# A change to a kernel

A Trainium2 kernel in Tile for eight cores. Each change is traced through the code before it is run; then its result is given, and at the end why.

## The inputs

From the reference program:

~~~python
D_MODEL = 1024
BATCH = 1
SEQ = 512
DEPTH = 2
CHUNK = 64
N_HEADS_DN = 8
HEAD_DIM_DN = 128
KEY_WIDTH = N_HEADS_DN * HEAD_DIM_DN
SHORT_CONV = 4
CONV_CH = D_MODEL
DW_WIDTH = 31
D_FF = 2816
IN_COLS = 4 * KEY_WIDTH + 2 * N_HEADS_DN + 2 * CONV_CH + 2 * D_MODEL
EPS = 1e-6
kernel_name = 'hybrid_gdn_conformer_macaron_trunk'
_drawn_inputs = setup_float32
def setup_float32(seed: int = 0) -> dict:
    key = jax.random.key(0)
    ks = jax.random.split(key, 24)
    def nrm(k, shape, scale):
        return jax.random.normal(k, shape, jnp.float32) * scale
    def gain(k, shape):
        return 1.0 + 0.02 * jax.random.normal(k, shape, jnp.float32)
    dt = jnp.exp(jax.random.uniform(ks[9], (DEPTH, N_HEADS_DN), jnp.float32,
                                    minval=float(np.log(1e-3)), maxval=float(np.log(1e-1))))
    return {
        'x': nrm(ks[0], (BATCH, SEQ, D_MODEL), 1.0),
        'ffn1_norm': gain(ks[1], (DEPTH, D_MODEL)),
        'ffn1_w_gate': nrm(ks[2], (DEPTH, D_MODEL, D_FF), D_MODEL ** -0.5),
        'ffn1_w_up': nrm(ks[3], (DEPTH, D_MODEL, D_FF), D_MODEL ** -0.5),
        'ffn1_w_down': nrm(ks[4], (DEPTH, D_FF, D_MODEL), D_FF ** -0.5),
        'mix_norm': gain(ks[5], (DEPTH, D_MODEL)),
        'w_in': nrm(ks[6], (DEPTH, D_MODEL, IN_COLS), D_MODEL ** -0.5),
        'qkv_conv_w': nrm(ks[7], (DEPTH, SHORT_CONV, 3 * KEY_WIDTH), SHORT_CONV ** -0.5),
        'a_log': jnp.log(jax.random.uniform(ks[8], (DEPTH, N_HEADS_DN), jnp.float32,
                                            minval=1.0, maxval=16.0)),
        'dt_bias': dt + jnp.log(-jnp.expm1(-dt)),
        'head_norm': gain(ks[10], (DEPTH, HEAD_DIM_DN)),
        'w_a_out': nrm(ks[11], (DEPTH, KEY_WIDTH, D_MODEL), KEY_WIDTH ** -0.5),
        'dw_conv_w': nrm(ks[12], (DEPTH, DW_WIDTH, CONV_CH), DW_WIDTH ** -0.5),
        'dw_conv_b': nrm(ks[13], (DEPTH, CONV_CH), 0.02),
        'conv_norm': gain(ks[14], (DEPTH, CONV_CH)),
        'w_b_out': nrm(ks[15], (DEPTH, CONV_CH, D_MODEL), CONV_CH ** -0.5),
        'w_o': nrm(ks[16], (DEPTH, D_MODEL, D_MODEL), D_MODEL ** -0.5),
        'ffn2_norm': gain(ks[17], (DEPTH, D_MODEL)),
        'ffn2_w_gate': nrm(ks[18], (DEPTH, D_MODEL, D_FF), D_MODEL ** -0.5),
        'ffn2_w_up': nrm(ks[19], (DEPTH, D_MODEL, D_FF), D_MODEL ** -0.5),
        'ffn2_w_down': nrm(ks[20], (DEPTH, D_FF, D_MODEL), D_FF ** -0.5),
        'final_norm': gain(ks[21], (D_MODEL,)),
    }
def setup_float32(seed=0):
    import zlib
    import numpy as np
    out = dict(_drawn_inputs(seed))
    spreads = {}
    factors = {'ffn1_norm': 4.189,
     'mix_norm': 3.152,
     'head_norm': 24.451,
     'dw_conv_b': 11.435,
     'conv_norm': 36.358,
     'ffn2_norm': 15.62,
     'final_norm': 20.375}
    for name, (base, spread) in spreads.items():
        noise = np.random.default_rng([zlib.crc32(name.encode()), seed]).standard_normal(out[name].shape)
        drawn = base * np.exp(spread * noise) if base else spread * noise
        out[name] = __import__('jax').numpy.asarray(drawn.astype(out[name].dtype))
    for name, factor in factors.items():
        out[name] = (out[name] * factor).astype(out[name].dtype)
    return out
def setup_inputs():
    return {k: jnp.asarray(v).astype(jnp.bfloat16) for k, v in setup_float32(0).items()}
~~~

## The kernel

This version passes the check below. Parts that the changes do not touch are left out, as marked.

~~~python
import collections
import heapq
import random
import einops
import ml_dtypes
import numpy as np
from concourse import bass, mybir
BF = mybir.dt.bfloat16
F32 = mybir.dt.float32
FR = mybir.dt.float32r
I32 = mybir.dt.int32
ACT = mybir.ActivationFunctionType
OP = mybir.AluOpType
GROUPS = [list(range(8))]
EPS = 1e-6
D = 1024
NL = 2
NB = 4
TB = 128
TO = TB // 8
FF = 352
FT = [(0, 128), (128, 128), (256, 96)]
NLEV = 7
VT = 4
PSB = 8
LAT = {("PE", "ACT"): 0.21, ("PE", "DVE"): 0.21, ("DVE", "PE"): 0.2, ("ACT", "PE"): 0.22, ("POOL", "PE"): 0.25,
       ("DVE", "ACT"): 0.15, ("DVE", "DVE"): 0.135, ("ACT", "DVE"): 0.17, ("ACT", "ACT"): 0.15, ("POOL", "DVE"): 0.1,
       ("POOL", "ACT"): 0.1, ("POOL", "POOL"): 0.11, ("DVE", "POOL"): 0.17, ("ACT", "POOL"): 0.19}
TICK = 3.41333
TICK0 = -1.69
SERVES = {"Exp": (0,), "Tanh": (0, 18), "Silu": (18,), "Softplus": (24,)}
LOAD = 1.29
CORES = ("core_a", "core_b", "hbm")
# ... lines 34 to 49 left out
class _Ref:
    def __init__(self, tile, ops, arr, plo, phi, fshape=None):
        self.tile, self.ops, self.arr, self.plo, self.phi = tile, ops, arr, plo, phi
        self.fshape = fshape
    def _with(self, op, arr, plo=None, phi=None):
        return _Ref(self.tile, self.ops + (op,), arr, self.plo if plo is None else plo, self.phi if phi is None else phi)
    def __getitem__(self, idx):
        if not isinstance(idx, tuple):
            idx = (idx,)
        lo, hi = self.plo, self.phi
        p = idx[0]
        if isinstance(p, slice):
            a, b, _ = p.indices(hi - lo)
            lo, hi = lo + a, lo + b
        arr = self.arr[(slice(None),) + tuple(idx[1:])]
        return self._with(lambda x: x[idx], arr, lo, hi)
    def rearrange(self, pat, **kw):
        return self._with(lambda x: x.rearrange(pat, **kw), einops.rearrange(self.arr, pat, **kw))
    def unsqueeze(self, i):
        return self._with(lambda x: x.unsqueeze(i), np.expand_dims(self.arr, i))
    def to_broadcast(self, shape):
        return self._with(lambda x: x.to_broadcast(shape), np.broadcast_to(self.arr, (1,) + tuple(shape[1:])))
    def bitcast(self, dt):
        return self._with(lambda x: x.bitcast(dt), self.arr)
    @property
    def n(self):
        return int(self.arr.size)
    def mask(self):
        m = np.zeros(self.tile.n, np.uint8)
        m[self.arr.ravel()] = 1
        return int.from_bytes(np.packbits(m).tobytes(), "big")
    def get(self):
        x = self.tile.get()
        for op in self.ops:
            x = op(x)
        return x
class _Tile(_Ref):
    def __init__(self, pool, shape, dt, name, tag=None, bufs=1, psum=False):
        n = int(np.prod(shape[1:]))
        self.n_, self.dt, self.psum, self.pool = n, dt, psum, pool
        self.shape, self.name, self.tag, self.bufs = shape, name, tag, bufs
        self.real, self.hist, self.users, self.left = None, [], set(), 0
        self.alive = False
        super().__init__(self, (), np.arange(n).reshape([1] + list(shape[1:])), 0, shape[0])
    @property
    def n(self):
        return self.n_
    def get(self):
        if self.real is None:
            kw = dict(name=self.name)
            if self.tag:
                kw.update(tag=self.tag)
                if self.bufs:
                    kw.update(bufs=self.bufs)
            self.real = self.pool.tile(self.shape, self.dt, **kw)
        return self.real
class _Op:
    def __init__(self, eng, emit, dur, lat):
        self.eng, self.emits, self.dur, self.lat = eng, [emit], dur, lat
        self.preds, self.succs, self.dma = {}, [], 0.0
        self.inst, self.tiles, self.prio, self.start, self.fin = None, set(), 0.0, 0.0, 0.0
        self.blk, self.manual, self.alt = 0, [], None
        self.cols, self.key, self.func = 0, None, None
class _Recorder:
    ENGS = ("PE", "DVE", "ACT", "POOL", "SP")
    def __init__(self, tc, nc):
        self.tc, self.nc, self.ops, self.open_mm = tc, nc, [], None
        self.blk, self.key = 0, None
    def touch(self, op, ref, write):
        t = ref.tile
        m = ref.mask()
        for (o, om, lo, hi, w) in t.hist:
            if o is not op and (write or w) and lo < ref.phi and ref.plo < hi and om & m:
                op.preds[o] = op.preds.get(o, False) or w
        if write:
            t.hist = [h for h in t.hist if not (h[1] | m == m and ref.plo <= h[2] and h[3] <= ref.phi)]
        t.hist.append((op, m, ref.plo, ref.phi, write))
        t.users.add(op)
        op.tiles.add(t)
    def add(self, eng, emit, dur, reads, writes, lat=0.1):
        op = _Op(eng, emit, dur, lat)
        op.blk, op.key = self.blk, self.key
        for r in reads:
            self.touch(op, r, False)
        for w in writes:
            self.touch(op, w, True)
        self.ops.append(op)
        return op
# ... lines 138 to 154 left out
    def call(self, eng, real, fn, args, kw):
        refs = [a for a in args if isinstance(a, _Ref)]
        out = kw.get("out", args[0] if args else None)
        writes = [out] if isinstance(out, _Ref) else []
        if isinstance(kw.get("accum_out"), _Ref):
            writes.append(kw["accum_out"])
        reads = [r for r in refs + [v for v in kw.values() if isinstance(v, _Ref)] if not any(r is w for w in writes)]
        def res(v):
            return v.get() if isinstance(v, _Ref) else v
        def emit():
            return getattr(real, fn)(*[res(a) for a in args], **{k: res(v) for k, v in kw.items()})
# ... lines 166 to 171 left out
        if eng == "PE":
            n = out.n
            f32 = any(r.tile.dt in (F32, FR) for r in reads)
            cols = max(n, 34) + (256 if f32 else 2)
            d = cols / 2150.0
            grp = self.open_mm
            stop = kw.get("stop", True)
            if grp is not None and grp[1].tile is out.tile and grp[2] < 8:
                op = grp[0]
# ... lines 181 to 183 left out
                for r in reads:
                    self.touch(op, r, False)
                self.touch(op, out, True)
                grp[2] += 1
            else:
# ... lines 189 to 202 left out
        return op
    def flex(self, out, in_, scale=None, only=None):
        nc = self.nc
        def get(v):
            return v.get() if isinstance(v, _Ref) else v
        def on_act():
            kw = {} if scale is None else {"scale": get(scale)}
            return nc.scalar.activation(out.get(), in_.get(), ACT.Copy, **kw)
        def on_dve():
            if scale is None:
                return nc.vector.tensor_copy(out.get(), in_.get())
            return nc.vector.tensor_scalar(out.get(), in_.get(), get(scale), None, op0=OP.mult)
        reads = [in_] + ([scale] if isinstance(scale, _Ref) else [])
        da = self.cost("ACT", "activation", out, reads)
        dv = self.cost("DVE", "tensor_copy", out, reads)
        if isinstance(scale, _Ref):
            da += 0.093
        if only == "ACT":
            return self.add("ACT", on_act, da, reads, [out], 0.14)
        op = self.add("DVE", on_dve, dv, reads, [out], 0.14)
        op.alt = {"DVE": (on_dve, dv), "ACT": (on_act, da)}
        return op
    def engine(self, eng, real):
        rec = self
        class E:
            def __getattr__(self, fn):
                return lambda *a, **kw: rec.call(eng, real, fn, a, kw)
        return E()
    def link(self):
        ops = self.ops
        for i, o in enumerate(ops):
            o.idx = i
            for p in o.preds:
                p.succs.append(o)
        for o in reversed(ops):
            o.path = max([s.path for s in o.succs], default=0.0) + (o.dur if not o.dma else o.dlat + o.dma + 0.35) + o.lat
    def schedule(self, weight):
# ... lines 240 to 259 left out
        def post(o):
            o.on = o.eng
            for e in (o.alt or (o.eng,)):
                ready[e].append(o)
# ... lines 264 to 267 left out
        def slots_ok(o):
            for t in o.tiles:
                if t.tag and not t.alive:
                    key = id(t.pool), t.tag
                    if free.setdefault(key, t.bufs or PSB) <= 0:
                        return False
                    if free[key] == 1:
# ... lines 275 to 277 left out
                        if q[0] is not t:
                            return False
            return True
        def bank_ok(o, e):
            for t in o.banks:
                if t.last and t.last[0] != e and t.last[1] + LAT.get((t.last[0], e), 0.2) > now + 1e-9:
                    return False
            return True
        while left:
            while done_q and done_q[0][0] <= now + 1e-9:
# ... lines 288 to 293 left out
            for e in self.ENGS:
# ... lines 295 to 315 left out
                for t in o.tiles:
                    if t.tag and not t.alive:
                        t.alive = True
                        free[id(t.pool), t.tag] -= 1
                if o.func and e == "ACT" and table not in SERVES[o.func]:
                    table = SERVES[o.func][0]
                    dur += LOAD
                if e == "PE":
                    todo, at = float(o.cols), now
                    while True:
                        while at >= tick + TICK - 1e-9:
                            full = cols >= 3060
# ... lines 328 to 352 left out
                left -= 1
                progress = True
                heapq.heappush(done_q, (o.fin, o.idx, o))
                for s in o.succs:
# ... lines 357 to 380 left out
    def best(self, trials):
# ... lines 382 to 385 left out
        for i in range(trials):
# ... lines 387 to 393 left out
            self.pen = pen = rng.choice((0.0, 1.0, 2.0, 4.0)) if i < trials // 2 else win[2][2]
            got = self.schedule(lambda o: lead * (NB - 1 - o.blk) + bias.get(o.key or "", 0.0))
            if self.debug:
                print(i, round(lead, 2), round(got[0], 2), round(win[0], 2))
# ... lines 398 to 400 left out
    def emit(self):
# ... lines 402 to 404 left out
        with self.tc.manual_schedule():
            for o, _, e in order:
# ... lines 407 to 411 left out
                for m in o.manual:
                    self.tc.add_manual_dep(o.inst.ins, m.inst.ins.name, mybir.DependencyInfo(mybir.DependencyClass.Sync, mybir.DependencyReason.DATA), reason="bulk load throttle")
def _tables():
# ... lines 415 to 420 left out
    for lev in range(NLEV):
# ... lines 422 to 425 left out
        masks.append(full.reshape(128, -1, 2, s)[:, :, 1].reshape(128, 64))
    ones = np.ones((128, 128), np.float32)
    small = np.concatenate([ident, ones] + masks + [np.tile(np.eye(TO, dtype=np.float32), (8, 64 // TO))], axis=1).astype(ml_dtypes.bfloat16)
    return np.concatenate([u, neg, pos, ident, ones], axis=1), small
def kernel(tc, ins, outs):
    nc = tc.nc
# ... lines 432 to 437 left out
    with contextlib.ExitStack() as st:
        def sb(name, bufs=1):
            return st.enter_context(tc.sbuf_pool(name=name, bufs=bufs))
        cp, wp, rp, kp = sb("const"), sb("weights"), sb("recv"), sb("work")
        psp = st.enter_context(tc.psum_pool(name="ps", bufs=8))
        _emit(tc, nc, ins, out, pid, tab, cp, wp, rp, kp, psp, nsem)
def _emit(tc, nc, ins, out, pid, tab, cp, wp, rp, kp, psp, nsem):
    rec = _Recorder(tc, nc)
    V, S, G, P, SP = (rec.engine(e, r) for e, r in (("DVE", nc.vector), ("ACT", nc.scalar), ("POOL", nc.gpsimd), ("PE", nc.tensor), ("SP", nc.sync)))
    def mm(shape, dt=F32):
        return _Tile(psp, shape, dt, "ps", "ps", None, True)
    gd = mm
    def wk(name, shape, dt=BF, bufs=4):
        return _Tile(kp, shape, dt, name, name, bufs)
    def act(o, i, f, **kw):
        return S.activation(o, i, f, **kw)
    def bc(ap, shape):
        return ap.to_broadcast(shape)
    xg = [[_Tile(rp, [128, 8, TO, 8], BF, f"xg{b}_{i}") for i in range(2)] for b in range(NB)]
    pr = [_Tile(rp, [128, 8, 8, TO], BF, f"pr{b}") for b in range(NB)]
    og = [_Tile(rp, [128, 8, TB], BF, f"og{b}") for b in range(NB)]
    cg = [_Tile(rp, [128, 8, 8, TO], BF, f"cg{b}") for b in range(NB)]
    ca = [_Tile(rp, [128, 8, TO], BF, f"ca{b}") for b in range(NB)]
    mgr = [_Tile(rp, [128, 8, TO], F32, f"mgr{b}") for b in range(NB)]
    shared = [t[:] for L in (*xg, pr, og, cg, ca, mgr) for t in L]
    shared = [t.get() for t in shared]
    with tc.collective(replica_groups=GROUPS, shared_outs=shared, sems=nsem) as cc:
        xin = ins["x"]
        tabs = _Tile(cp, [128, 5 * 128], F32, "tabs")
        tabs_b = _Tile(cp, [128, 6, 128], BF, "tabs_b")
        Ut, negm, posm, onesf = tabs[:, 0:128], tabs[:, 128:256], tabs[:, 256:384], tabs[:, 512:640]
        ident, ones, identf = tabs_b[:, 0, :], tabs_b[:, 1, :], tabs[:, 384:512]
        prow = _Tile(kp, [128, 2, 128], BF, "prow")
        V.memset(prow[:], 0.0)
        wz = _Tile(kp, [128, 512], BF, "wz")
        V.memset(wz[:], 0.0)
        pz = mm([128, 512])
        for i in range(8):
            rec.open_mm = None
            P.matmul(pz[:], wz[:, 0:128], wz[:], start=True, stop=True)
        warm = _Tile(kp, [128, 1], F32, "warm")
        V.memset(warm[:], 0.0)
        act(warm[:], warm[:], ACT.Exp)
        tb3 = tab[1][:, :].rearrange("p (a b) -> p a b", b=128)
        ldx = [_Tile(kp, [128, 1024], BF, "xnat", "fpt", 4) for b in range(NB)]
        def load_x(b):
            SP.dma_start(out=ldx[b][:], in_=xin[0, b * TB:(b + 1) * TB, :])
        load_x(0)
        SP.dma_start(out=tabs_b[:, 0:2, :], in_=tb3[:, 0:2, :])
        SP.dma_start(out=prow[0:16, 0, :], in_=ins["ffn1_norm"][:, :].flatten().rearrange("(a b) -> a b", b=128))
        bulk = []
        def ld(dst, src, throttle=True, depth=2, slow=1.0):
            o = SP.dma_start(out=dst, in_=src)
            o.dma *= slow
            if throttle and len(bulk) >= depth:
                o.preds[bulk[-depth]] = True
                o.manual.append(bulk[-depth])
            if throttle:
                bulk.append(o)
        wgu = {}
        wdn = {}
        def load_gu(l, w, th=True):
            t = _Tile(wp, [128, 2, 8, FF], BF, "wgu", "wgu", 2)
            for i, n in enumerate(("gate", "up")):
                src = ins[f"ffn{w}_w_{n}"][l].rearrange("(k p) f -> p k f", p=128)
                for h in range(2):
                    ld(t[:, i, 4 * h:4 * h + 4, :], src[:, 4 * h:4 * h + 4, :], th)
            wgu[l, w] = t
        def load_dn(l, w, th=True):
            t = _Tile(wp, [128, 3, 1024], BF, "wdn", "wdn", 2)
            src = ins[f"ffn{w}_w_down"][l]
            for k in range(2):
                ld(t[:, k, :], src[k * 128:k * 128 + 128, :], th)
            ld(t[0:96, 2, :], src[256:352, :], th)
            wdn[l, w] = t
        wgs = [_Tile(wp, [128, 8, 130], BF, f"wg{i}") for i in range(2)]
        win, wab, wya, wyb, wo = {}, {}, {}, {}, {}
        def load_mix1(l):
            t = _Tile(wp, [128, 7, 8, 128], BF, "win", "win", 1)
            t2 = wgs[l % 2]
            src = ins["w_in"][l].rearrange("(k p) f -> p k f", p=128)
            for j in range(2):
                SP.dma_start(out=t2[:, :, 128 + j:129 + j], in_=src[:, :, bass.ds(pid + 4096 + 8 * j, 1)]).dma = 0.45
            for seg in range(8):
                if seg == 4 and l == 0:
                    load_small()
                off = seg * 1024 if seg < 4 else 4112 + (seg - 4) * 1024
                for h in range(2):
                    dst = t2[:, 4 * h:4 * h + 4, 0:128] if seg == 3 else t[:, seg - (seg > 3), 4 * h:4 * h + 4, :]
                    ld(dst, src[:, 4 * h:4 * h + 4, bass.ds(pid * 128 + off, 128)], depth=3 if l == 0 else 2, slow=1.92)
            win[l], wab[l] = t, t2
        def load_mix2(l):
            ta = _Tile(wp, [128, 8, 128], BF, "wya", "wya", 1)
            tb = _Tile(wp, [128, 8, 128], BF, "wyb", "wyb", 1)
            to = _Tile(wp, [128, 8, 128], BF, "wo", "wo", 1)
            sb_, sa_ = (ins[n][l].rearrange("(k p) f -> p k f", p=128) for n in ("w_b_out", "w_a_out"))
            for h in range(2):
                ld(tb[:, 4 * h:4 * h + 4, :], sb_[:, 4 * h:4 * h + 4, :], depth=3 if l == 0 else 2, slow=1.92)
            for h in range(2):
                ld(ta[:, 4 * h:4 * h + 4, :], sa_[:, 4 * h:4 * h + 4, :], depth=3 if l == 0 else 2, slow=1.92)
            so = ins["w_o"][l].rearrange("(k p) f -> p k f", p=128)
            for h in range(2):
                ld(to[:, 4 * h:4 * h + 4, :], so[:, 4 * h:4 * h + 4, :], depth=3 if l == 0 else 2, slow=1.92)
            wya[l], wyb[l], wo[l] = ta, tb, to
        sel = tabs_b[:, 5, 64:64 + TO]
        def nmask(lev):
            return tabs_b[:, 2 + lev // 2, 64 * (lev % 2):64 * (lev % 2) + 64].rearrange("p (g s) -> p g s", s=1 << lev)
        load_gu(0, 1, False)
        load_x(1)
        load_dn(0, 1, False)
        xo_all = _Tile(wp, [TO, NB, 1024], BF, "xo", "ddw", 1)
        xo_nat = [xo_all[:, b, :] for b in range(NB)]
        SP.dma_start(out=tabs_b[:, 2:6, :], in_=tb3[:, 2:6, :])
        SP.dma_start(out=xo_all[:], in_=xin[0, :, :].rearrange("(b s) d -> s b d", s=TB)[bass.ds(pid * TO, TO), :, :])
        load_x(2)
        SP.dma_start(out=tabs[:], in_=tab[0][:, :])
        load_x(3)
        for i, n in enumerate(("mix_norm", "conv_norm", "ffn2_norm")):
            SP.dma_start(out=prow[16 + 16 * i:32 + 16 * i, 0, :], in_=ins[n][:, :].flatten().rearrange("(a b) -> a b", b=128))
        SP.dma_start(out=prow[64:72, 0, :], in_=ins["final_norm"][:].rearrange("(a b) -> a b", b=128))
        adb = _Tile(cp, [128, 2, 2], BF, "adb")
        def load_small():
            SP.dma_start(out=prow[0:62, 1, :], in_=ins["dw_conv_w"][:, :, :].flatten().rearrange("(a b) -> a b", b=128))
            SP.dma_start(out=prow[62:64, 1, :], in_=ins["dw_conv_b"][:, :])
            SP.dma_start(out=prow[64:66, 1, :], in_=ins["head_norm"][:, :])
            qcw = ins["qkv_conv_w"][:, :, :].rearrange("l t (s c) -> (l t) s c", c=1024)
            for i in range(3):
                SP.dma_start(out=prow[66 + 8 * i:74 + 8 * i, 1, :], in_=qcw[:, i, bass.ds(pid * 128, 128)])
            SP.dma_start(out=adb[:, 0, :], in_=ins["a_log"][:, :].flatten().partition_broadcast(128))
            SP.dma_start(out=adb[:, 1, :], in_=ins["dt_bias"][:, :].flatten().partition_broadcast(128))
        load_mix1(0)
        load_mix2(0)
        load_gu(0, 2)
        load_dn(0, 2)
        for l in range(1, NL):
            load_gu(l, 1)
            load_dn(l, 1)
            load_mix1(l)
            load_mix2(l)
            load_gu(l, 2)
            load_dn(l, 2)
        pcol = _Tile(cp, [128, 2, 128], F32, "pcol")
        def pcols(i, lo, hi):
            pt = gd([128, 128], BF)
            P.transpose(pt[:, lo:hi], prow[lo:hi, i, :], ident[lo:hi, lo:hi])
            V.tensor_copy(pcol[:, i, lo:hi], pt[:, lo:hi])
        def nw(kind, l):
            o = {"f1": 0, "mix": 16, "conv": 32, "f2": 48, "fin": 64}[kind] + 8 * l
            return pcol[:, 0, o:o + 8]
        def wb(kind, l, n):
            return bc(nw(kind, l).unsqueeze(2), [128, 8, n])
        dtb = _Tile(cp, [128, 2], F32, "dtb")
        negA = _Tile(cp, [128, 2], F32, "negA")
        hn2 = _Tile(cp, [128, 2], F32, "hn2")
        pcolh = _Tile(cp, [128, 62], F32, "pcolh")
        dwb2 = _Tile(cp, [128, 2], F32, "dwb2")
        mhalf = _Tile(cp, [128, TO], F32, "mhalf")
        V.memset(mhalf[:], -0.5)
        def params():
            pcols(0, 0, 72)
            pcols(1, 0, 90)
            V.tensor_copy(dtb[:], adb[:, 1, :])
            act(negA[:], adb[:, 0, :], ACT.Exp)
            V.tensor_scalar(negA[:], negA[:], -1.0, None, op0=OP.mult)
            V.tensor_scalar(dwb2[:], pcol[:, 1, 62:64], 2.0, None, op0=OP.mult)
            V.tensor_scalar(pcolh[:], pcol[:, 1, 0:62], 0.5, None, op0=OP.mult)
            V.tensor_scalar(hn2[:], pcol[:, 1, 64:66], 0.5, None, op0=OP.mult)
        diag_dw, diag_sc = {}, {}
        def build_diag(l):
            d = _Tile(wp, [128, 31 - VT, 128], BF, "ddw", "ddw", 1)
            s = _Tile(wp, [128, 3, 4, 128], BF, "dsc", "dsc", 1)
            for k in range(3):
                for t in range(4):
                    c = 66 + 8 * k + 4 * l + t
                    rec.flex(s[:, k, t, :], ident, pcol[:, 1, c:c + 1])
            for t in range(VT, 31):
                rec.flex(d[:, t - VT, :], ident, pcolh[:, 31 * l + t:31 * l + t + 1])
            diag_dw[l], diag_sc[l] = d, s
        xs = [_Tile(cp, [128, 8, TO], F32, f"xs{b}") for b in range(NB)]
        cq = [_Tile(cp, [128, 3, 3 + NB * TB], BF, "cq")] * NL
        cd = [_Tile(cp, [128, 30 + NB * TB], BF, "cd")] * NL
        for l in range(1):
            V.memset(cq[l][:, :, 0:3], 0.0)
            V.memset(cd[l][:, 0:30], 0.0)
        Sbf, S32 = {}, {}
        sems = list(cc.sems)
        nx = [0]
        def xch(dst, src, **kw):
            s = sems[nx[0]]
            nx[0] += 1
            def emit():
                d = dst.get()
                inc = cc.remote_dma_broadcast_einops(d, src.get(), remote_sem=s, **kw)
                cc.wait_inc(s, inc, acquire=[d])
            o = rec.add("POOL", emit, 0.06, [src], [dst], 0.4)
            o.dma, o.dlat = dst.n * 256 / 355e3, 0.35
        cur = {}
        gi = [0] * NB
        def rstd_from(ms, n):
            rs = wk("rstd", [128, TO], F32)
            G.tensor_tensor(rs[:, 0:n], ms, mhalf[:, 0:n], op=OP.pow)
            return rs
        sqs = [_Tile(kp, [128, 8, 128], BF, f"sqs{i}") for i in range(NB)]
        for i, t in enumerate(sqs):
            (V, G)[i % 2].memset(t[:], 0.0)
        def rstd_col(b, src):
            sq = sqs[b]
            V.tensor_tensor(sq[:, :, 0:TO], src, src, op=OP.mult)
            ps = gd([128, 1])
            for k in range(8):
                P.matmul(ps[:], sq[:, k, :], ones[:, 0:1], start=(k == 0), stop=(k == 7))
            ms = wk("nms", [128, 1], F32)
            V.tensor_scalar(ms[:], ps[:], 1.0 / D, EPS, op0=OP.mult, op1=OP.add)
            rs = wk("nrs", [128, 1], F32)
            G.tensor_tensor(rs[:], ms[:], mhalf[:, 0:1], op=OP.pow)
            return rs
        def ssum_bc(b, src):
            rs = rstd_col(b, src)
            dg = wk("ndg", [128, TO], FR)
            rec.flex(dg[:], identf[:, 0:TO], rs[:, 0:1])
            pb = gd([128, TO])
            P.matmul(pb[:], onesf.bitcast(FR), dg[:], start=True, stop=True)
            return pb
        def norm_own(b, kind, l):
            rs = ssum_bc(b, xs[b][:])
            xw = wk("nxw", [128, 8, TO], F32)
            G.tensor_tensor(xw[:], xs[b][:], wb(kind, l, TO), op=OP.mult)
            xn = wk("nxn", [128, TO, 8])
            V.tensor_tensor(xn[:].rearrange("p t k -> p k t"), xw[:], bc(rs[:].unsqueeze(1), [128, 8, TO]), op=OP.mult)
            return xn
        def gather_x(b, kind, l):
            xn = norm_own(b, kind, l)
            dst = xg[b][gi[b] % 2]
            gi[b] += 1
            xch(dst[:], xn[:], repeat="R p t k -> S p R t k")
            cur[b] = ("g", dst)
        def rhs(b, k):
            kind, t = cur[b]
            return t[:, :, :, k].rearrange("p a b -> p (a b)") if kind == "g" else t[:, k, :]
        def start(b):
            xt = cg[b][:].rearrange("p a b c -> p a (b c)")
            scr = xg[b][0][:].rearrange("p a b c -> p (a b c)")
            ss = wk("ss", [128, 2], F32)
            act(scr[:, 0:576], ldx[b][:, 0:576], ACT.Square, accum_out=ss[:, 0:1])
            V.scalar_tensor_tensor(scr[:, 576:1024], ldx[b][:, 576:1024], 1.0, ldx[b][:, 576:1024], op0=OP.mult, op1=OP.mult, accum_out=ss[:, 1:2])
            ms = wk("ms0", [128, 1], F32)
            V.tensor_scalar(ms[:], ss[:, 0:1], 1.0 / D, EPS, op0=OP.mult, op1=OP.add)
            V.scalar_tensor_tensor(ms[:], ss[:, 1:2], 1.0 / D, ms[:], op0=OP.mult, op1=OP.add)
            rs = rstd_from(ms[:], 1)
            xn = og[b][:].rearrange("p a b -> p (a b)")
            V.tensor_scalar(xn[:], ldx[b][:], rs[:, 0:1], None, op0=OP.mult)
            if b == 0:
                w0 = _Tile(kp, [128, 8], F32, "w0")
                pw = gd([128, 8], BF)
                P.transpose(pw[:], prow[0:8, 0, :], ident[0:8, 0:8])
                V.tensor_copy(w0[:], pw[:])
                W0.append(w0)
            w0 = W0[0]
            for lo, hi in ((0, 5), (5, 8)):
                pt = mm([128, hi - lo, 128], BF)
                for k in range(lo, hi):
                    P.transpose(pt[:, k - lo, :], xn[:, k * 128:(k + 1) * 128], ident)
                if lo == 0:
                    V.tensor_tensor(xt[:, lo:hi, :], pt[:], bc(w0[:, lo:hi].unsqueeze(2), [128, hi - lo, 128]), op=OP.mult)
                else:
                    for k in range(lo, hi):
                        rec.flex(xt[:, k, :], pt[:, k - lo, :], w0[:, k:k + 1], only="ACT")
            cur[b] = ("l", xt)
        W0 = []
        def own(b):
            pt = gd([128, 8, TO], BF)
            for k in range(8):
                P.transpose(pt[:, k, :], xo_nat[b][:, k * 128:(k + 1) * 128], tabs_b[0:TO, 0, 0:TO])
            V.tensor_copy(xs[b][:], pt[:])
        def ffn(b, l, w):
            W, Wd = wgu[l, w], wdn[l, w]
            h = wk("h", [128, 3, TB])
            pt2 = mm([128, 2, 96])
            for k in range(8):
                P.matmul(pt2[:], rhs(b, k), W[:, :, k, 256:352], start=(k == 0), stop=(k == 7))
            t = wk("ft1", [128, 96], F32, bufs=3)
            act(t[:], pt2[:, 0, :], ACT.Tanh, scale=0.5)
            p = wk("fp1", [128, 96], F32, bufs=2)
            V.scalar_tensor_tensor(p[:], t[:], 1.0, pt2[:, 0, :], op0=OP.add, op1=OP.mult)
            ht = wk("fh1", [128, 96])
            V.tensor_tensor(ht[:], p[:], pt2[:, 1, :], op=OP.mult)
            ps = mm([128, 4, TB])
            for i in range(2):
                for j in range(2):
                    for k in range(8):
                        P.matmul(ps[:, 2 * i + j, :], W[:, i, k, j * 128:j * 128 + 128], rhs(b, k), start=(k == 0), stop=(k == 7))
            t = wk("ft2", [128, 2, TB], F32, bufs=3)
            act(t[:], ps[:, 0:2, :], ACT.Tanh, scale=0.5)
            p = wk("fp2", [128, 2, TB], F32, bufs=2)
            V.scalar_tensor_tensor(p[:], t[:], 1.0, ps[:, 0:2, :], op0=OP.add, op1=OP.mult)
            V.tensor_tensor(h[:, 0:2, :], p[:], ps[:, 2:4, :], op=OP.mult)
            pth = gd([96, 128], BF)
            P.transpose(pth[:], ht[:], ident)
            rec.flex(h[0:96, 2, :], pth[:])
            pt = wk("fpt", [128, 1024])
            for mp in range(2):
                ps = mm([128, 512])
                for kk, (o, n) in enumerate(FT):
                    P.matmul(ps[:], h[0:n, kk, :], Wd[0:n, kk, 512 * mp:512 * mp + 512], start=(kk == 0), stop=(kk == 2))
                rec.flex(pt[:, 512 * mp:512 * mp + 512], ps[:])
            pn = pr[b][:].rearrange("p a b c -> p (a b c)")
            xch(pn, pt[:], rearrange="R (S t) f -> S (R t) f")
            ps = gd([128, 8, TO])
            for k in range(8):
                P.matmul(ps[:, k, :], pn[:, 128 * k:128 * k + 128], sel, start=True, stop=True)
            V.scalar_tensor_tensor(xs[b][:], ps[:], 0.25, xs[b][:], op0=OP.mult, op1=OP.add)
        M = {}
        def m_proj(b, l):
            m = M[b] = {}
            W = win[l]
            off = b * TB
            def projn(s0, n):
                ps = mm([128, n, TB])
                for j in range(n):
                    for k in range(8):
                        P.matmul(ps[:, j, :], W[:, s0 + j, k, :], rhs(b, k), start=(k == 0), stop=(k == 7))
                return ps
            ps = projn(0, 3)
            rec.flex(cq[l][:, :, 3 + off:3 + off + TB], ps[:])
            pab = gd([128, 130])
            for k in range(8):
                P.matmul(pab[:], rhs(b, k), wab[l][:, k, :], start=(k == 0), stop=(k == 7))
            m["ab"] = pab[:, 128:130]
            t = wk("gt", [128, 128], F32, bufs=2)
            act(t[:], pab[:, 0:128], ACT.Tanh, scale=0.5)
            sg = wk("sg", [128, 128])
            V.scalar_tensor_tensor(sg[:], t[:], 1.0, pab[:, 0:128], op0=OP.add, op1=OP.mult)
            m["sg"] = sg
            ps = projn(3, 4)
            t = wk("tg", [128, 3, TB])
            act(t[:], ps[:, 1:4, :], ACT.Tanh, scale=0.5)
            V.scalar_tensor_tensor(cd[l][:, 30 + off:30 + off + TB], t[:, 0, :], 1.0, ps[:, 0, :], op0=OP.add, op1=OP.mult)
            m["tg"] = t
        def m_conv(b, l):
            off = b * TB
            qkv = wk("qkv", [128, 3, TB])
            ps = mm([128, 3, TB])
            for i in range(3):
                for t in range(4):
                    P.matmul(ps[:, i, :], diag_sc[l][:, i, t, :], cq[l][:, i, off + t:off + t + TB], start=(t == 0), stop=(t == 3))
            th = wk("sct", [128, 3, TB], F32, bufs=2)
            act(th[:], ps[:], ACT.Tanh, scale=0.5)
            V.scalar_tensor_tensor(qkv[:], th[:], 1.0, ps[:], op0=OP.add, op1=OP.mult)
            M[b]["qkv"] = qkv
        def m_dw(b, l):
            off = b * TB
            w = pcol[:, 1, 31 * l:31 * l + 31]
            def tap(t):
                return cd[l][:, off + t:off + t + TB]
            acc = wk("dacc", [128, TB], F32, bufs=3)
            V.tensor_scalar(acc[:], tap(0), w[:, 0:1], dwb2[:, l:l + 1], op0=OP.mult, op1=OP.add)
            for t in range(1, VT):
                V.scalar_tensor_tensor(acc[:], tap(t), w[:, t:t + 1], acc[:], op0=OP.mult, op1=OP.add)
            ps = mm([128, TB])
            for t in range(VT, 31):
                P.matmul(ps[:], diag_dw[l][:, t - VT, :], tap(t), start=(t == VT), stop=(t == 30))
            cr = wk("cr", [128, TB])
            V.scalar_tensor_tensor(cr[:], acc[:], 0.5, ps[:], op0=OP.mult, op1=OP.add)
            xch(ca[b][:], cr[:], rearrange="R p (S t) -> S p R t")
        def m_cn(b, l):
            rs = ssum_bc(b, ca[b][:])
            cw = wk("cw", [128, 8, TO], F32, bufs=2)
            G.tensor_tensor(cw[:], ca[b][:], wb("conv", l, TO), op=OP.mult)
            cn = wk("cn", [128, 8, TO], F32, bufs=2)
            V.tensor_tensor(cn[:], cw[:], bc(rs[:].unsqueeze(1), [128, 8, TO]), op=OP.mult)
            th = wk("cth", [128, 8, TO], F32, bufs=2)
            act(th[:], cn[:], ACT.Tanh, scale=0.5)
            cs = wk("cs", [128, 8, TO])
            V.scalar_tensor_tensor(cs[:], th[:], 1.0, cn[:], op0=OP.add, op1=OP.mult)
            xch(cg[b][:], cs[:], repeat="R p k t -> S p R k t")
        def m_gate(b, l):
            m = M[b]
            ab = m["ab"]
            beta = wk("beta", [128, 1], F32)
            act(beta[:], ab[:, 1:2], ACT.Tanh, scale=0.5)
            g = wk("g", [128, 1], F32)
            act(g[:], ab[:, 0:1], ACT.Softplus, bias=dtb[:, l:l + 1])
            gr = wk("gr", [128, 2], FR)
            V.tensor_scalar(gr[:], bc(g[:], [128, 2]), negA[:, l:l + 1], None, op0=OP.mult)
            V.tensor_scalar(beta[:], beta[:], 0.5, 0.5, op0=OP.mult, op1=OP.add)
            pg = gd([128, 2])
            P.matmul(pg[:], Ut.bitcast(FR), gr[:], start=True, stop=True)
            gcc = wk("gcc", [128, 1], F32)
            V.tensor_copy(gcc[:], pg[:, 0:1])
            gB = wk("gB", [128, 128], FR, bufs=2)
            V.tensor_scalar(gB[:], onesf, gr[:, 0:1].bitcast(F32), None, op0=OP.mult)
            pr_ = gd([128, 128])
            P.matmul(pr_[:], gB[:], Ut.bitcast(FR), start=True, stop=True)
            d1 = wk("d1", [128, 128], F32, bufs=2)
            d2 = wk("d2", [128, 128], F32, bufs=2)
            V.scalar_tensor_tensor(d2[:], pr_[:], gcc[:, 0:1], posm, op0=OP.subtract, op1=OP.add)
            V.scalar_tensor_tensor(d1[:], pr_[:], gcc[:, 0:1], negm, op0=OP.subtract, op1=OP.add)
            dec = wk("dec", [128, 128])
            act(dec[:], d2[:], ACT.Exp, scale=-1.0)
            decT = wk("decT", [128, 128])
            act(decT[:], d1[:], ACT.Exp)
            eg = wk("eg", [128, 128], F32)
            act(eg[:], pr_[:], ACT.Exp)
            s4 = wk("s4", [128, 1], F32)
            V.tensor_tensor(s4[:], pr_[:, 127:128], gcc[:], op=OP.subtract)
            act(s4[:], s4[:], ACT.Exp)
            egc = wk("egc", [128, 1], F32)
            act(egc[:], gcc[:], ACT.Exp)
            m.update(beta=beta, decT=decT, dec=dec, eg=eg, s4=s4, egc=egc)
        def m_prep(b, l):
            m = M[b]
            qkv = m["qkv"]
            kT = qkv[:, 1, :]
            nk, nv = gd([128, 128], BF), gd([128, 128], BF)
            P.transpose(nk[:], kT, ident)
            P.transpose(nv[:], qkv[:, 2, :], ident)
            scr = wk("scrk", [128, 128], bufs=2)
            ssk = wk("ssk", [128, 1], F32)
            act(scr[:], nk[:], ACT.Square, accum_out=ssk[:])
            V.tensor_scalar(ssk[:], ssk[:], 4e-6, None, op0=OP.add)
            rk = rstd_from(ssk[:], 1)
            s1 = wk("s1", [128, 1], F32)
# ... lines 860 to 864 left out
            V.tensor_scalar(s2[:], s2[:], 0.5, None, op0=OP.mult)
            pk = gd([128, 128])
            P.matmul(pk[:], kT, kT, start=True, stop=True)
            Mx = wk("Mx", [128, 128])
            V.scalar_tensor_tensor(Mx[:], pk[:], s1[:, 0:1], m["dec"][:], op0=OP.mult, op1=OP.mult)
            kbg = wk("kbg", [128, 128])
            kd = wk("kd", [128, 128])
            vb = wk("vb", [128, 128])
            rec.flex(kbg[:], nk[:], s3[:, 0:1])
            rec.flex(kd[:], nk[:], m["s4"][:, 0:1])
            rec.flex(vb[:], nv[:], s2[:, 0:1])
            pa = gd([128, 128])
            P.matmul(pa[:], kT, qkv[:, 0, :], start=True, stop=True)
            att = wk("att", [128, 128])
            V.tensor_tensor(att[:], pa[:], m["decT"][:], op=OP.mult)
            q2 = wk("q2", [128, TB], bufs=2)
            G.tensor_tensor(q2[:], qkv[:, 0, :], qkv[:, 0, :], op=OP.mult)
            pq = gd([128, 1])
            P.matmul(pq[:], q2[:], ones[:, 0:1], start=True, stop=True)
            eq = wk("eq", [128, 1], F32)
            V.tensor_scalar(eq[:], pq[:], EPS * 128.0, 4e-6 * EPS * 128.0, op0=OP.mult, op1=OP.add)
            qd = wk("qd", [128, 128])
            G.tensor_tensor(qd[:], qkv[:, 0, :], m["eg"][:], op=OP.mult)
            m.update(kbg=kbg, kd=kd, vb=vb, Mx=Mx, att=att, qd=qd, eq=eq)
        def m_inv(b, l):
            m = M[b]
            Mx = m["Mx"]
            TT = wk("TT", [128, 128])
            rec.flex(TT[:], ident)
            T = None
            for lev in range(NLEV):
                n = 1 << lev
                def half(t):
                    return t.rearrange("p (g h s) -> p g h s", h=2, s=n)[:, :, 1, :]
                Y = wk("Y", [128, 64 // n, n])
                pY = gd([128, 64 // n, n])
                P.matmul(pY[:], Mx[:], half(TT[:]), start=True, stop=True)
                V.tensor_tensor(Y[:], pY[:], nmask(lev), op=OP.mult)
                if lev == 0:
                    V.tensor_tensor(half(TT[:]), Y[:], half(TT[:]), op=OP.add)
                else:
                    pTT = gd([128, 64 // n, n])
                    P.matmul(pTT[:], T[:], Y[:], start=True, stop=True)
                    V.tensor_tensor(half(TT[:]), pTT[:], half(TT[:]), op=OP.add)
                if lev < NLEV - 1:
                    pT = gd([128, 128], BF)
                    P.transpose(pT[:], TT[:], ident)
                    T = wk("T", [128, 128])
                    rec.flex(T[:], pT[:])
            m["TT"] = TT
            pW = gd([128, 128])
            P.matmul(pW[:], m["kbg"][:], TT[:], start=True, stop=True)
            nw_ = wk("nw", [128, 128])
            rec.flex(nw_[:], pW[:], -1.0)
            m["nw"] = nw_
        def m_rec(b, l):
            m = M[b]
            oT = wk("oT", [128, TB])
            first, last = b == 0, b == NB - 1
            pv = gd([128, 128])
            P.matmul(pv[:], m["TT"][:], m["vb"][:], start=True, stop=first)
            if not first:
                P.matmul(pv[:], m["nw"][:], Sbf[l][:], start=False, stop=True)
            vp = wk("vp", [128, 128])
            rec.flex(vp[:], pv[:])
            po = gd([128, 128])
            if not first:
                P.matmul(po[:], m["qd"][:], Sbf[l][:], start=True, stop=False)
            P.matmul(po[:], m["att"][:], vp[:], start=first, stop=True)
            if not last:
                pS = gd([128, 128])
                P.matmul(pS[:], m["kd"][:], vp[:], start=True, stop=True)
                nb = wk("Sbf", [128, 128], bufs=3)
                nf = wk("S32", [128, 128], F32, bufs=3)
                if first:
                    rec.flex(nb[:], pS[:])
                    rec.flex(nf[:], pS[:])
                else:
                    e = m["eg"][:, 127:128]
                    V.scalar_tensor_tensor(nb[:], S32[l][:], e, pS[:], op0=OP.mult, op1=OP.add)
                    V.scalar_tensor_tensor(nf[:], S32[l][:], e, pS[:], op0=OP.mult, op1=OP.add)
                Sbf[l], S32[l] = nb, nf
            scr = wk("scro", [128, 128], bufs=2)
            so = wk("so", [128, 1], F32)
            act(scr[:], po[:], ACT.Square, accum_out=so[:])
            V.scalar_tensor_tensor(so[:], so[:], 1.0 / 128, m["eq"][:, 0:1], op0=OP.mult, op1=OP.add)
            rs = rstd_from(so[:], 1)
            on = wk("on", [128, 128])
            V.scalar_tensor_tensor(on[:], po[:], rs[:, 0:1], m["sg"][:], op0=OP.mult, op1=OP.mult)
            pt = gd([128, 128], BF)
            P.transpose(pt[:], on[:], ident)
            rec.flex(oT[:], pt[:], hn2[:, l:l + 1])
            xch(og[b][:], oT[:], repeat="R p f -> S p R f")
        def m_yb(b, l):
            m = M[b]
            ps = mm([128, TB])
            for k in range(8):
                P.matmul(ps[:], wyb[l][:, k, :], cg[b][:, :, k, :], start=(k == 0), stop=(k == 7))
            mb = wk("mb", [128, TB])
            V.scalar_tensor_tensor(mb[:], m["tg"][:, 2, :], 1.0, ps[:], op0=OP.add, op1=OP.mult)
            m["mb"] = mb
        def m_ya(b, l):
            m = M[b]
            ps = mm([128, TB])
            for k in range(8):
                P.matmul(ps[:], wya[l][:, k, :], og[b][:, k, :], start=(k == 0), stop=(k == 7))
            ma = wk("ma", [128, TB])
            V.scalar_tensor_tensor(ma[:], m["tg"][:, 1, :], 1.0, ps[:], op0=OP.add, op1=OP.mult)
            mg = wk("mg", [128, TB])
            V.scalar_tensor_tensor(mg[:], m["mb"][:], 0.5, ma[:], op0=OP.mult, op1=OP.add)
            xch(pr[b][:].rearrange("p a b c -> p a (b c)"), mg[:], repeat="R p f -> S p R f")
        def m_out(b, l):
            ps = mm([128, TB])
            mga = pr[b][:].rearrange("p a b c -> p a (b c)")
            for k in range(8):
                P.matmul(ps[:], wo[l][:, k, :], mga[:, k, :], start=(k == 0), stop=(k == 7))
            ob = wk("ob", [128, TB], F32, bufs=2)
            rec.flex(ob[:], ps[:], 0.5)
            xch(mgr[b][:], ob[:], rearrange="R p (S t) -> S p R t")
            V.tensor_tensor(xs[b][:], xs[b][:], mgr[b][:], op=OP.add)
        def final(b):
            xw = wk("xwf", [128, 8, TO], bufs=2)
            V.tensor_tensor(xw[:], xs[b][:], wb("fin", 0, TO), op=OP.mult)
            rs = rstd_col(b, xs[b][:])
            fs = _Tile(kp, [TO, 8, 128], BF, "fs", "fpt", 4)
            for h in range(2):
                pt = gd([TO, 4, 128], BF)
                for k in range(4):
                    P.transpose(pt[:, k, :], xw[:, 4 * h + k, :], ident)
                rec.flex(fs[:, 4 * h:4 * h + 4, :], pt[:], rs[0:TO, 0:1])
            fo = xg[b][0][:].rearrange("p a b c -> p (a b c)")
            xch(fo, fs[:].rearrange("p k c -> p (k c)"), repeat="R p f -> S (R p) f")
            for h in range(2):
                (SP, S)[h].dma_start(out=out[0, b * TB:(b + 1) * TB, 512 * h:512 * h + 512], in_=fo[:, 512 * h:512 * h + 512])
        def at(name, fn, b, l, *a):
            rec.blk, rec.key = b, f"{name}{b}{l}"
            fn(b, *a)
        B = range(NB)
        for b in B:
            at("start", start, b, 0)
            if b == 0:
                rec.blk = NB - 1
                params()
        for b in B:
            at("own", own, b, 0)
        for l in range(NL):
            for b in B:
                at("ffn1", ffn, b, l, l, 1)
                at("gx", gather_x, b, l, "mix", l)
            rec.blk, rec.key = NB - 1, f"diag{l}"
            build_diag(l)
            for b in B:
# ... lines 1017 to 1022 left out
                at("cn", m_cn, b, l, l)
                at("rec", m_rec, b, l, l)
                at("yb", m_yb, b, l, l)
                at("ya", m_ya, b, l, l)
                at("out", m_out, b, l, l)
                at("gf", gather_x, b, l, "f2", l)
            for b in B:
# ... lines 1030 to 1032 left out
                else:
                    at("fin", final, b, l)
        rec.emit()
~~~

## The check

Each version is built for the chip and then run in the instruction-level simulator with its race detector on. The run must end, and the outputs must be finite and agree with the reference within bounds. A version can fail by a data race, a semaphore race, a deadlock, NaN or inf, wrong values, a read of memory that it has not written, or a refusal by the build. The simulator fills memory that was never written with NaN and refuses most reads of bytes that still belong to an earlier tile. Tile gives a tile its slot at its first write; tiles of one tag take their slots in the order in which the code first writes them, while other ready work may be reordered; a deadlock over slots is found when the kernel is built. The race detector takes semaphore waits and drains, with what follows from them, as order. Queue order serves between TensorE's matmuls and transposes, except in the row-tile case below; on another engine it does not order a compute instruction's write after an earlier compute instruction's read, whatever the distance. It also counts as data races, when nothing orders them, two engines on one PSUM bank and 32-partition quadrant, reads included; two matmuls from different row tiles of one tiling mode into one bank and quadrant; and two Pool instructions in which different Q7 cores both read or both write the same 16 partitions, the cores being counted from each operand's start partition. A wait on an engine's compute instruction covers its earlier compute instructions. Most reads of SBUF or PSUM bytes last written under another tensor's name are refused, padding included.

## Change 1, to the kernel above

~~~diff
--- before.py
+++ after.py
@@ -637,26 +637,27 @@
             rs = wk("rstd", [128, TO], F32)
             G.tensor_tensor(rs[:, 0:n], ms, mhalf[:, 0:n], op=OP.pow)
             return rs
-        sqs = [_Tile(kp, [128, 8, 128], BF, f"sqs{i}") for i in range(NB)]
-        for i, t in enumerate(sqs):
-            (V, G)[i % 2].memset(t[:], 0.0)
+        identD = _Tile(cp, [128, TO], F32, "identD")
+        V.tensor_scalar(identD[:], identf[:, 0:TO], 1.0 / D, None, op0=OP.mult)
         def rstd_col(b, src):
-            sq = sqs[b]
-            V.tensor_tensor(sq[:, :, 0:TO], src, src, op=OP.mult)
-            ps = gd([128, 1])
-            for k in range(8):
-                P.matmul(ps[:], sq[:, k, :], ones[:, 0:1], start=(k == 0), stop=(k == 7))
+            sq = wk("sq", [128, 8, TO])
+            V.tensor_tensor(sq[:], src, src, op=OP.mult)
+            ps = gd([128, 8, TO])
+            P.matmul(ps[:], ones, sq[:], start=True, stop=True)
             ms = wk("nms", [128, 1], F32)
-            V.tensor_scalar(ms[:], ps[:], 1.0 / D, EPS, op0=OP.mult, op1=OP.add)
+            junk = wk("nj", [128, 8, TO], bufs=2)
+            V.scalar_tensor_tensor(junk[:], ps[:], EPS * D / 8, bc(identD[:].unsqueeze(1), [128, 8, TO]), op0=OP.add, op1=OP.mult, accum_out=ms[:])
             rs = wk("nrs", [128, 1], F32)
             G.tensor_tensor(rs[:], ms[:], mhalf[:, 0:1], op=OP.pow)
             return rs
         def ssum_bc(b, src):
             rs = rstd_col(b, src)
-            dg = wk("ndg", [128, TO], FR)
-            rec.flex(dg[:], identf[:, 0:TO], rs[:, 0:1])
+            dg = wk("ndg", [128, 2, TO])
+            V.tensor_scalar(dg[:, 0, :], identf[:, 0:TO], rs[:, 0:1], None, op0=OP.mult)
+            V.scalar_tensor_tensor(dg[:, 1, :], identf[:, 0:TO], rs[:, 0:1], dg[:, 0, :], op0=OP.mult, op1=OP.subtract)
             pb = gd([128, TO])
-            P.matmul(pb[:], onesf.bitcast(FR), dg[:], start=True, stop=True)
+            for i in range(2):
+                P.matmul(pb[:], ones, dg[:, i, :], start=(i == 0), stop=(i == 1))
             return pb
         def norm_own(b, kind, l):
             rs = ssum_bc(b, xs[b][:])
~~~

### Trace

1. The diff, hunk by hunk.
 - The four `sqs{i}` tiles ([128, 8, 128] bf16, pool `kp`) and their V/G memsets go.
 - `identD` ([128, 16] F32, pool `cp`, no tag) is written once from `identf[:, 0:TO]` times 1/1024.
 - `rstd_col`: `sq` becomes a tagged work tile [128, 8, 16] bf16, 4 slots. `ps` becomes [128, 8, 16] F32, one PSUM slot. Eight matmuls with `sq` stationary become one with `ones` stationary and `sq` moving.
 - The `tensor_scalar` that scaled and added EPS becomes a `scalar_tensor_tensor` with `accum_out=ms[:]` and a junk output `nj` (bf16, 2 slots).
 - `ssum_bc`: `ndg` goes from [128, 16] FR to [128, 2, 16] bf16, filled by two DVE instructions. The single FR matmul becomes two bf16 matmuls into `pb`.
 - No semaphore is named by the diff.

2. `identD`: who writes its source? `identf` is `tabs[:, 384:512]`, filled by `SP.dma_start(out=tabs[:], in_=tab[0][:, :])`, recorded before the new line. `touch` therefore gives the new `tensor_scalar` a predecessor on that DMA, and Tile sets the wait. Row p of `identf[:, 0:TO]` holds a 1 at column p for p < 16. For p from 16 to 127 the 1 lies outside the first 16 columns. `_tables` is partly left out, but its returned concatenation puts `ident` fourth, and the earlier `dg` depended on those rows being zero. So rows 16 to 127 of `identD` are all zero.

3. `sq` write: the source is `xs[b][:]` (F32 [128, 8, 16]) or `ca[b][:]` (bf16, same shape), and the output has that shape too. All 128 elements per partition are written before the matmul reads them, so the lost memsets leave no unwritten padding: the new `sq` has no columns beyond 16. The removed memsets carried only the waits of the old squarings and matmuls on them.

4. The matmul: `P.matmul(ps[:], ones, sq[:], start=True, stop=True)`. K = 128, M = 128, N = 8·16 = 128 F32 columns, 512 bytes, inside one 2 KiB bank. Both operands are bf16. Each output partition m receives the same numbers: ps[m, k, t] = sum over p of sq[p, k, t]. `ones` comes from `tabs_b[:, 1, :]`, loaded by the early `tabs_b[:, 0:2, :]` DMA.

5. Is the accumulate instruction legal? `in0` is `ps` in PSUM. `in1` is `bc(identD[:].unsqueeze(1), [128, 8, TO])` in SBUF, so only one tensor input comes from PSUM. The broadcast in the recorder goes from (1, 1, 16) to (1, 8, 16), which is valid. `accum_out` is F32, and `start` already uses the same instruction with a bf16 output and an F32 accumulator. The recorder's `call` adds `accum_out` to `writes`, so `ms` has a producer. No objection here.

6. Values for partitions 0 to 15. Partition m keeps only column t = m, giving sum over k of (ps[m, k, m] + EPS·128)/1024. Eight terms of EPS·128/1024 make EPS. The result is the mean square plus EPS for token m, equal to the old formula.

7. Values for partitions 16 to 127. Every factor from `identD` is 0, and ps is finite, so each product is 0 and `ms` is exactly 0. The EPS term is added before the multiplication by `identD`, so it vanishes there too. In the earlier form, columns 16 to 127 of `sqs` were zero, and `V.tensor_scalar(ms[:], ps[:], 1.0 / D, EPS, ...)` left EPS = 1e-6 in those partitions, giving a finite 1000 after the power.

8. What does the next line do with a zero? `G.tensor_tensor(rs[:], ms[:], mhalf[:, 0:1], op=OP.pow)` covers all 128 partitions, and `mhalf` is -0.5 throughout. Zero to the power -0.5 is +inf, on 112 partitions. The Trainium skill does not say that this power clamps anything, and no line of the code bounds `ms` or `rs`.

9. Does the inf stay in unused rows? In `final`, `rec.flex(fs..., rs[0:TO, 0:1])` takes only 16 partitions, so there it would be unused. In `ssum_bc` it is not. `V.tensor_scalar(dg[:, 0, :], identf[:, 0:TO], rs[:, 0:1], ...)` runs over all partitions: for p = 16, the product is 0 · inf = NaN in each of 16 columns, and likewise up to p = 127. The second instruction computes 0 · inf − NaN, also NaN.

10. Spread. `P.matmul(pb[:], ones, dg[:, i, :], ...)` contracts over all 128 partitions. Every column t gets 112 NaN addends, so `pb` is NaN in all [128, 16]. `norm_own` then multiplies `xw` by `bc(rs[:]...)` and `xn` is wholly NaN. First trip: `gather_x` after layer 0 `ffn1`, block 0. `xch` broadcasts it to `xg[0][0]` on all eight cores, and the mixer's matmuls consume it. The middle trips through `m_cn` and the last `gather_x` for `f2` meet the same zero. `xs` becomes NaN through `m_out`, hence so does the final output.

11. Remaining places, ordering: is `dg[:, 1, :]` safe reading `dg[:, 0, :]` just written by the same engine? Same-engine read after write needs a semaphore, as the Trainium skill's VectorE page warns. The recorder emits through Tile, which generates it. `pb` groups its two matmuls with start on i = 0 and stop on i = 1, on one tile of its own bank.

12. Slots and space: `sq` (4), `nj` (2) and `ndg` (4) are each released after a short local chain, with no held reader across blocks. PSUM use is still one slot for `ps` and one for `pb`. SBUF shrinks: four tiles of 2048 bytes leave, while about 1.5 KiB of `sq` and `nj` and 64 bytes of `identD` arrive. `schedule` and `slots_ok` are partly left out, but these chains add no longer-held slot.

13. Precision of the hi/lo bf16 pair: the residual row restores about 16 bits on the diagonal, which would be adequate if the other rows were finite.

14. Weighing. No race, slot cycle or illegal operand was found. The zero `ms` in partitions 16 to 127 follows from the data layout on every schedule, and the inf, then the NaN, arises at the first `ssum_bc`. The forecast is non-finite values, met at the first mixer normalisation of layer 0.

Verdict before the run: it produces NaN or inf (chance of passing: 3 in 100).

### Result

The version produced NaN or inf.

~~~text
concourse.bass_interp.WorkerFailure: Worker process crashed during simulation: 1 (exit code 1), 2 (exit code 1), 3 (exit code 1), 4 (exit code 1), 5 (exit code 1), 6 (exit code 1), 7 (exit code 1), 8 (exit code 1)
Worker 1 raised bass_rust.NonfiniteError: nrs_607 has 112 nonfinite elements, 87.5%
(The other workers' errors are in this exception's `raised`, and on stderr.)
~~~

## Trying a fix

Steps 7 and 8 hold: `nrs_607` is the `rs` tile tagged "nrs", and its 112 nonfinite elements, 87.5% of 128, are partitions 16 to 127, where `ms` is zero. The simulator stops there, before step 9's NaN. EPS must be added after the masked sum.

~~~diff
--- before.py
+++ after.py
@@ -647,5 +647,6 @@
             ms = wk("nms", [128, 1], F32)
             junk = wk("nj", [128, 8, TO], bufs=2)
-            V.scalar_tensor_tensor(junk[:], ps[:], EPS * D / 8, bc(identD[:].unsqueeze(1), [128, 8, TO]), op0=OP.add, op1=OP.mult, accum_out=ms[:])
+            V.scalar_tensor_tensor(junk[:], ps[:], 0.0, bc(identD[:].unsqueeze(1), [128, 8, TO]), op0=OP.add, op1=OP.mult, accum_out=ms[:])
+            V.tensor_scalar(ms[:], ms[:], EPS, None, op0=OP.add)
             rs = wk("nrs", [128, 1], F32)
             G.tensor_tensor(rs[:], ms[:], mhalf[:, 0:1], op=OP.pow)
~~~

Partitions 0 to 15 keep the mean square plus EPS. The other 112 now hold EPS, so `rs` is about 1000 there and both `dg` products are zero. The added instruction works in place and takes no slot. The remaining risk is what the early stop hid: the two-part bf16 `dg`, the new `sq` and `nj` slots, and a searched schedule whose order may shift. None shows a fault in the printed lines. Chance of passing: 88 in 100.

The patched version passed the check.

The run confirms that the added floor removes the nonfinite `nrs`; the patched version was not run on a chip. The patch cures the fault and gives up only the folding of EPS into the product, one more VectorE instruction per call. "EPS must be added after the masked sum" is too strict: with EPS left in the product, a floor under `ms` before the power that does not change partitions 0 to 15, such as a maximum with EPS, would also do. No other printed place needs mending.

## Why change 1 failed

A sum masked by `identD` is zero wherever a partition's slice of the identity is zero, and an EPS inside the product is masked with it; a power of -0.5 needs a positive base in every partition whose result is used later. The rule is arithmetic in the code. Before the change, `V.tensor_scalar(ms[:], ps[:], 1.0 / D, EPS, ...)` added EPS after the scaling, in padded rows too.

On a chip (not run) the same arithmetic harms the result: `dg` takes 0·inf = NaN in 112 partitions, and the `ones` matmul contracts over all 128, so all of `pb` is NaN. The harm assumes the ordinary inf for zero to the power -0.5.

The trace in hindsight. Step 7 decided it, and the runs bear it out. Step 8 carried the zero to inf; the message confirms nonfinite elements in `nrs` without saying that they are inf. The NaN of steps 9 and 10 was not seen, since the simulator stopped earlier.

Step 2 inferred the layout of `identf` partly from the left-out part of `_tables`; the count in the message agrees with it. Step 12 leaned on the partly omitted `schedule` and `slots_ok`. The patched version keeps the PSUM operand, the broadcast, the `dg` pair and the slot counts, so the doubts closed in steps 5, 11, 12 and 13 stayed harmless in the simulator.

To carry over. When a normalisation's EPS is moved inside a product with a mask or identity slice, check every partition where the mask is zero, follow the power of zero, and see whether a later matmul contracts over those partitions.
